# A change to a kernel

A Trainium2 kernel in raw Bass. Each change is traced through the code before it is run; then its result is given, and at the end why.

## The inputs

From the reference program:

~~~python
D_MODEL = 1024
BATCH = 1
SEQ = 512
DEPTH = 2
DEC_BATCH = 8
DEC_SEQ = 8
PAST_LEN = 4096
PAGE_SIZE = 128
D_MIX = D_MODEL
D_HALF = D_MIX // 2
LRU_HEADS = 8
LRU_HEAD_DIM = D_HALF // LRU_HEADS
LRU_CONV = 4
RG_C = 8.0
SC_CONV = 3
FFN_CONV = 3
D_FF = 2816
N_IN = 5 * D_HALF
EPS = 1e-6
kernel_name = "hybrid_rglru_shortconv_convffn_step"
_drawn_inputs = setup_inputs
def setup_inputs(seed: int = 0) -> dict:
    key = jax.random.key(seed)
    ks = iter(jax.random.split(key, 40))
    nrm = lambda shape, s: jax.random.normal(next(ks), shape, jnp.float32) * s
    d = {}
    d["x_prompt"] = nrm((BATCH, SEQ, D_MODEL), 1.0)
    d["x_sample"] = nrm((DEC_BATCH, DEC_SEQ, D_MODEL), 1.0)
    d["c_prompt"] = nrm((BATCH, D_MODEL), 1.0)
    d["c_sample"] = nrm((DEC_BATCH, D_MODEL), 1.0)
    d["state_lru_h"] = nrm((DEPTH, DEC_BATCH, D_HALF), 0.5)
    d["state_lru_conv"] = nrm((DEPTH, DEC_BATCH, LRU_CONV - 1, D_HALF), 0.5)
    d["state_sc_conv"] = nrm((DEPTH, DEC_BATCH, SC_CONV - 1, D_HALF), 0.5)
    d["state_ffn_conv"] = nrm((DEPTH, DEC_BATCH, FFN_CONV - 1, D_FF), 0.5)
    d["w_ada"] = nrm((DEPTH, D_MODEL, 6 * D_MODEL), 0.5 * D_MODEL ** -0.5)
    d["b_ada"] = nrm((DEPTH, 6 * D_MODEL), 0.01)
    d["norm1_g"] = 1.0 + nrm((DEPTH, D_MODEL), 0.01)
    d["norm2_g"] = 1.0 + nrm((DEPTH, D_MODEL), 0.01)
    d["w_in"] = nrm((DEPTH, D_MODEL, N_IN), D_MODEL ** -0.5)
    d["lru_conv_w"] = nrm((DEPTH, LRU_CONV, D_HALF), LRU_CONV ** -0.5)
    d["lru_conv_b"] = nrm((DEPTH, D_HALF), 0.01)
    d["lru_wa"] = nrm((DEPTH, LRU_HEADS, LRU_HEAD_DIM, LRU_HEAD_DIM), LRU_HEAD_DIM ** -0.5)
    d["lru_ba"] = nrm((DEPTH, D_HALF), 0.01)
    d["lru_wx"] = nrm((DEPTH, LRU_HEADS, LRU_HEAD_DIM, LRU_HEAD_DIM), LRU_HEAD_DIM ** -0.5)
    d["lru_bx"] = nrm((DEPTH, D_HALF), 0.01)
    u = jax.random.uniform(next(ks), (DEPTH, D_HALF), jnp.float32, 0.9, 0.999)
    a0 = u ** (1.0 / RG_C)
    d["lru_lambda"] = jnp.log(a0) - jnp.log1p(-a0)
    d["sc_conv_w"] = nrm((DEPTH, SC_CONV, D_HALF), SC_CONV ** -0.5)
    d["w_out"] = nrm((DEPTH, D_MIX, D_MODEL), D_MIX ** -0.5)
    d["ffn_w_up"] = nrm((DEPTH, D_MODEL, 2 * D_FF), D_MODEL ** -0.5)
    d["ffn_conv_w"] = nrm((DEPTH, FFN_CONV, D_FF), FFN_CONV ** -0.5)
    d["ffn_w_down"] = nrm((DEPTH, D_FF, D_MODEL), D_FF ** -0.5)
    d["final_g"] = 1.0 + nrm((D_MODEL,), 0.01)
    return d
def setup_inputs(seed=0):
    import zlib
    import numpy as np
    out = dict(_drawn_inputs(seed))
    spreads = {}
    factors = {'norm1_g': 3.772,
     'norm2_g': 26.719,
     'lru_ba': 43.319,
     'lru_bx': 30.467,
     'final_g': 31.062,
     'lru_conv_b': 4.554}
    for name, (base, spread) in spreads.items():
        noise = np.random.default_rng([zlib.crc32(name.encode()), seed]).standard_normal(out[name].shape)
        drawn = base * np.exp(spread * noise) if base else spread * noise
        out[name] = __import__('jax').numpy.asarray(drawn.astype(out[name].dtype))
    for name, factor in factors.items():
        out[name] = (out[name] * factor).astype(out[name].dtype)
    return out
~~~

## The kernel

This version passes the check below. Parts that the changes do not touch are left out, as marked.

~~~python
from contextlib import ExitStack
import concourse.bass as bass
from concourse import mybir
F32 = mybir.dt.float32
F32R = mybir.dt.float32r
ALU = mybir.AluOpType
ACT = mybir.ActivationFunctionType
P = 128
EPS = 1e-6
RG_C = 8.0
def hybrid_trunk_kernel(nc, a, o):
    L, D = a["w_ada"].shape[:2]
    SEQ = a["x_prompt"].shape[1]
    NB, TS = a["x_sample"].shape[:2]
    DH = a["lru_lambda"].shape[1]
    DFF = a["ffn_conv_w"].shape[2]
    HD = a["lru_wa"].shape[2]
    KX, KH, KF = D // P, DH // P, DFF // P
    HALF = (SEQ + NB * TS) // 2
    HP, HB = SEQ // 2, NB // 2
    HS = HALF - HP
    TOK = 2 * HALF
    PADS = 3
    SB0, SW = PADS + SEQ, PADS + TS
    PADW = SB0 + NB * SW
    NJ = 1 + NB
# ... lines 27 to 30 left out
    V_FW, V_SH, V_SLC, V_SSC, V_SF, V_SP, V_NSP, VN = 108, 174, 206, 302, 366, 718, 722, 726
    VT = [(0, 108, 4, 0), (1, 98, 4, 108), (2, 96, 4, 206), (3, 64, 4, 302),
          (4, 128, 5, 0), (5, 128, 5, 128), (6, 96, 5, 256)]
    N_LCS, N_SCS, N_HS, N_LCP, N_SCP, N_HP, N_FP, N_FS, NN = 0, 96, 160, 192, 204, 212, 216, 260, 612
    NST = [(0, 96), (96, 96), (192, 68), (260, 128), (388, 128), (516, 96)]
# ... lines 36 to 40 left out
    T_UP, T_DN = [28, 52, 76], [44, 68, 88]
    TL, PL = 96, 48
    MOD_SH1, MOD_G1, MOD_SH2, MOD_SC2, MOD_G2 = 0, 16, 24, 32, 40
    MOD_SC1 = 8
    with ExitStack() as ctx:
        def sb(name, shape, dt=F32):
            return ctx.enter_context(nc.sbuf_tensor(name, shape, dt))
        def sem(name):
            return ctx.enter_context(nc.semaphore(name))
        X = sb("X", [P, KX, 2, HALF])
        NH = sb("norm_hi", [P, KX, 2, HALF], F32R)
        NL = sb("norm_lo", [P, KX, 2, HALF], F32R)
        MH = sb("mid_hi", [P, 8, 2, HALF], F32R)
        ML = sb("mid_lo", [P, 8, 2, HALF], F32R)
        RAW = sb("w_raw", [P, 2, 8, 256])
        WH = sb("w_hi", [P, 2, 8, 256], F32R)
        WL = sb("w_lo", [P, 2, 8, 256], F32R)
        AW = sb("ada_w", [P, 2048])
        CT = sb("silu_c", [P, KX, 32])
        VEC = sb("vec", [P, L, VN])
        CUR = sb("vec_now", [P, VN])
        MOD = sb("mod", [P, 6 * KX, NJ])
        GS = sb("gain", [P, KX, NJ])
        BNEXT = sb("bias_next", [P, 16])
        ADS = sb("ada_rows", [P, 512])
        BLK = sb("gate_w", [P, 2, KH, P])
        IDN = sb("ident", [P, P])
        ONE = sb("ones", [P, P])
        AVG = sb("avg", [P, 1])
        EPST = sb("eps", [P, 1])
        STD = sb("std", [P, 6])
        RST = sb("rstd", [P, 6])
        FG = sb("final_gain", [P, KX])
        NS = sb("new_states", [P, NN])
        SMALL = sb("small", [P, 160])
        XTMP = sb("x_tmp", [P, 2, NST_])
        WORK = sb("work", [P, 15 * PADW])
        def wk(i):
            return WORK[:, i * PADW:(i + 1) * PADW]
        CIN = [wk(0), wk(1)]
        XC = [wk(2 + c) for c in range(KH)]
        Z = [wk(6 + c) for c in range(KH)]
        TR, TI, TT = wk(10), wk(11), wk(12)
        HID = [wk(13), wk(14)]
# ... lines 85 to 95 stand in the diff
        B_R, B_I, B_MISC, B_ADA = 4, 5, 6, 7
        def halves(t):
            return t[:, 0:TOK].rearrange("p (h n) -> p h n", h=2)
        def pr(t3):
            return t3[:, :, 0:HP]
        def sm(t3):
            return t3[:, :, HP:HALF].rearrange("p h (b t) -> p h b t", t=TS)
        def pp(t):
            return t[:, PADS:SB0].rearrange("p (h n) -> p h n", h=2)
        def spad(t):
            return t[:, SB0:PADW].rearrange("p (b n) -> p b n", b=NB)
        def sp4(t):
            return t[:, SB0:PADW].rearrange("p (h b n) -> p h b n", h=2, b=HB)[:, :, :, PADS:SW]
        def slot(s):
            return PS[:, 2 * s:2 * s + 2, 0:HALF]
        def perseq(v):
            return v.rearrange("p (h b u) -> p h b u", h=2, u=1).broadcast_to([P, 2, HB, TS])
        def token_tiles():
            return [(i, i // 2, (i % 2) * P, P) if i < 4 else (i, i - 4, HP, HS) for i in range(6)]
        tile_done = sem("tile_done")
        psum_free = [sem("psum_free0"), sem("psum_free1")]
        raw_full = [sem("raw_full0"), sem("raw_full1")]
        hi_done, lo_done = sem("hi_done"), sem("lo_done")
        ada_w_full, ada_slices = sem("ada_w_full"), sem("ada_slices")
        ada_rows_ready, ada_cols_done, mod_ready = sem("ada_rows_ready"), sem("ada_cols_done"), sem("mod_ready")
        blk_full, gate_done, gate_read, xc_ready = sem("blk_full"), sem("gate_done"), sem("gate_read"), sem("xc_ready")
        lru_act, m2_ready, scan_ready = sem("lru_act"), sem("m2_ready"), sem("scan_ready")
        conv_out, gelu_out = sem("conv_out"), sem("gelu_out")
        lru_prod, prod_hi, mid_ready = sem("lru_prod"), sem("prod_hi"), sem("mid_ready")
        norm_f, norm_hi, norm_ready = sem("norm_f"), sem("norm_hi_ready"), sem("norm_ready")
        x_ready, sq_ready, acc_ready = sem("x_ready"), sem("sq_ready"), sem("acc_ready")
        stat_done, std_ready, diag_ready, rs_done = sem("stat_done"), sem("std_ready"), sem("diag_ready"), sem("rs_done")
        ns_ready, ns_rows, ns_out = sem("ns_ready"), sem("ns_rows"), sem("ns_out")
        dve_step, act_step, pool_step = sem("dve_step"), sem("act_step"), sem("pool_step")
        c_in, v_in, x_in, ident_ready = sem("c_in"), sem("v_in"), sem("x_in"), sem("ident_ready")
        c_cols, c_sig, c_ready, v_cols, v_ready = sem("c_cols"), sem("c_sig"), sem("c_ready"), sem("v_cols"), sem("v_ready")
# ... lines 132 to 137 stand in the diff
            return l * TL + t + 5
        def read(l, t):
            return l * (TL // 2) + t // 2 + 2
        @block.sync
        def _(sp):
            for r, src in ((0, a["c_prompt"]), (8, a["c_sample"])):
                src = src.rearrange("b (k p) -> (b k) p", p=P)
                sp.dma_start(VROW[r:r + src.shape[0], 14, :], src).then_inc(c_in, 16)
            sp.dma_start(VROW[72:80, 14, :], a["final_g"].rearrange("(k p) -> k p", p=P)).then_inc(c_in, 16)
            sp.dma_start(XROW[:, 0:4, :], a["x_prompt"][0].rearrange("(a p) n -> p a n", p=P)).then_inc(x_in, 16)
# ... lines 148 to 153 stand in the diff
                sp.dma_start(RAW[:, s, 0:src.shape[1], :], src).then_inc(raw_full[s], 16)
            with sp.Fori(0, L) as l:
# ... lines 156 to 181 left out
        def _(pool):
# ... lines 183 to 190 left out
            def ada_load(n, l, r, k):
                chunk = l * KX + k
                pool.wait_ge(ada_slices, n + 1)
# ... lines 194 to 201 stand in the diff
                for m, w in enumerate(("lru_wa", "lru_wx")):
                    for q in range(2):
                        src = a[w][bass.ds(l, 1)].rearrange("o (c q) i j -> q i (o c) j", q=2)[q]
                        pool.dma_start(BLK[q * HD:(q + 1) * HD, m, :, q * HD:(q + 1) * HD], src).then_inc(blk_full, 16)
# ... lines 206 to 210 left out
        def _(pe):
            T = nc.tensor
# ... lines 213 to 237 stand in the diff
                pe.wait_ge(ada_rows_ready, m)
                for q in range(4):
                    last = T.transpose(PS[:, B_MISC, q * P:(q + 1) * P], ADS[:, q * P:(q + 1) * P], IDN[:])
                last.then_inc(ada_cols_done, 1)
            def norm_stats(m):
                pe.wait_ge(acc_ready, m)
                for i, h, t0, w in token_tiles():
                    last = T.matmul(PS[0:w, B_ADA, i:i + 1], ACC[:, h * HALF + t0:h * HALF + t0 + w], AVG[:],
                                    start=True, stop=True)
                last.then_inc(stat_done, 1)
# ... lines 248 to 265 stand in the diff
                    pe.wait_ge(x_ready, k - 1)
# ... lines 267 to 300 stand in the diff
                            T.matmul(PS[:, B_MISC, m * NST_:(m + 1) * NST_], BLK[:, m, c, :],
# ... lines 302 to 315 stand in the diff
                        for i, (c0, n) in enumerate(NST):
# ... lines 317 to 332 stand in the diff
                    last = T.transpose(PS[0:w, 2 * s + k // 4, (k % 4) * P:(k % 4 + 1) * P], X[:, k, h, t0:t0 + w], IDN[:])
                last.then_inc(y_cols, 1)
        @block.scalar
        def _(act):
# ... lines 337 to 354 left out
            def split(l, n, q=0):
                s = n % 2
                act.wait_ge(raw_full[s], l * (8 * PL) + q * 16 + 16 * (n // 2 + 1))
                act.wait_ge(tile_done, l * TL + q * 4 + (2 * n + 2))
                A(WH[:, s], RAW[:, s], ACT.Copy).then_inc(hi_done, 1)
            def ada_rows(m, first=False):
                act.wait_ge(ada_slices, m * 8 + 1)
                if not first:
                    act.wait_ge(ada_cols_done, m - 1)
                A(ADS[:], PS[:, B_ADA, :], ACT.Copy).then_inc(ada_rows_ready, 1)
            def std(m):
# ... lines 366 to 380 stand in the diff
                A(VEC[:, l, 366:718], PS[:, 5, 0:352], ACT.Copy).then_inc(v_ready, 1)
            act.wait_ge(v_ready, 2 * L)
            for l in range(L):
# ... lines 384 to 403 stand in the diff
                act.wait_ge(ns_out, l * (16 * len(NSO)) + 16)
                for c in range(KH):
                    act.wait_ge(tile_done, done(l, T_CS + c))
                    A(pp(Z[c]), pr(slot(c % 2)), ACT.Copy)
# ... lines 408 to 414 stand in the diff
                        act.wait_ge(scan_ready, l * 4 + c)
                    act.wait_ge(gate_done, l * 8 + (2 * c + 3))
                    for m, (row, b, v) in enumerate(((TR, B_R, V_BA), (TI, B_I, V_BX))):
                        bias = CUR[:, v + c:v + c + 1]
# ... lines 419 to 425 left out
                    A(TT[:, PADS:], TT[:, PADS:], ACT.Sqrt).then_inc(lru_act, 1)
                def sc_round(c):
                    act.wait_ge(psum_free[c % 2], read(l, T_BS + c))
# ... lines 429 to 434 stand in the diff
                sc_round(1)
                split(l, 8)
# ... lines 437 to 441 left out
                for c in range(KH):
# ... lines 443 to 445 left out
                    A(CIN[c % 2][:, PADS:PADS + TOK].rearrange("p (h n) -> p h n", h=2), slot(c % 2),
                      ACT.Gelu_apprx_tanh).then_inc(psum_free[c % 2], 1)
                    if c == 1:
                        split(l, 10)
                    act.wait_ge(lru_prod, l * 4 + (c + 1))
# ... lines 451 to 456 stand in the diff
                    square(l * 16 + 8, m)
# ... lines 458 to 464 stand in the diff
                    with act.Fori(0, K // 2) as q:
                        split(l, T_UP[g] // 2 + 1, q)
# ... lines 467 to 478 left out
                    nd = T_DN[g] // 2
                    split(l, nd + 1)
                    if g < 2:
# ... lines 482 to 508 stand in the diff
        def _(dve):
            V = nc.vector
# ... lines 511 to 520 left out
            def split(l, n, q=0):
                s = n % 2
                dve.wait_ge(hi_done, l * PL + q * 2 + (n + 1))
                V.tensor_tensor(WL[:, s], RAW[:, s], WH[:, s].bitcast(F32), ALU.subtract).then_inc(lo_done, 1)
            def low(dst_lo, src, hi, signal):
                V.tensor_tensor(dst_lo, src, hi.bitcast(F32), ALU.subtract).then_inc(signal, 1)
            def product(row, g2, g4, src, signal):
                V.tensor_tensor(pr(halves(row)), g2, pr(src), ALU.mult)
                V.tensor_tensor(sm(halves(row)), g4, sm(src), ALU.mult).then_inc(signal, 1)
            def modulation(m, c0, bias):
                dve.wait_ge(ada_cols_done, m)
                out = MOD[:, c0:c0 + 16, :].rearrange("p (g q) j -> p g q j", g=4)
# ... lines 533 to 549 stand in the diff
                    ins.then_inc(acc_ready, 1)
            def rstd(m):
                dve.wait_ge(std_ready, m)
                step(V.reciprocal(RST[:], STD[:]))
                V.tensor_tensor(DIAG, IDN[:].rearrange("p (u n) -> p u n", u=1).broadcast_to([P, 6, P]),
# ... lines 555 to 573 stand in the diff
                                       op0=ALU.mult, op1=ALU.add)
                tmp = XTMP[:, s].rearrange("p (h b t) -> p h b t", h=2, t=TS)
                V.tensor_tensor(tmp, sm(slot(s)), perseq(mod(1, NJ)), ALU.mult).then_inc(psum_free[s], 1)
# ... lines 577 to 582 left out
            def conv3(out, row, w):
                step(V.tensor_scalar(out[:, PADS:], row[:, PADS:], w(2), None, ALU.mult))
                for k in range(2):
                    ins = V.scalar_tensor_tensor(out=out[:, PADS:], in0=row[:, k + 1:PADW - 2 + k], scalar=w(k),
                                                 in1=out[:, PADS:], op0=ALU.mult, op1=ALU.add)
                    if k == 0:
                        step(ins)
                return ins
# ... lines 591 to 596 left out
            V.tensor_copy(FG[:], PS[:, B_MISC, 72:80]).then_inc(c_ready, 1)
            for k in range(KX):
# ... lines 599 to 611 stand in the diff
            step(V.tensor_tensor(Zs, E, Q, ALU.mult))
            step(V.tensor_tensor(Z2, Zs, Zs, ALU.mult))
# ... lines 614 to 617 left out
            for l in range(L):
                m0, q0 = M0[:, 4 * l:4 * l + 4], Q[:, 4 * l:4 * l + 4]
                step(V.tensor_scalar(m0, VEC[:, l, V_LAM:V_LAM + 4], -1.0, 0.0, ALU.mult, ALU.max))
                step(V.scalar_tensor_tensor(out=m0, in0=q0, scalar=2.0, in1=m0, op0=ALU.mult, op1=ALU.add))
# ... lines 622 to 635 stand in the diff
                nlcs = NS[:, N_LCS:N_LCS + 96].rearrange("p (b k c) -> p b k c", k=3, c=KH)
# ... lines 637 to 691 left out
                def short_conv(c):
                    s = c % 2
                    step(conv3(CIN[0], Z[c], lambda k: CUR[:, V_SW + 4 * k + c:V_SW + 4 * k + c + 1]))
                    dve.wait_ge(tile_done, done(l, T_BS + c))
                    product(HID[s], pp(CIN[0]), sp4(CIN[0]), slot(s), psum_free[s])
# ... lines 697 to 703 stand in the diff
                lru_scan(0)
                split(l, 6)
                c_times_h(3)
                lru_m2(1)
# ... lines 708 to 718 stand in the diff
                lru_scan(3)
# ... lines 720 to 729 left out
                for m in range(KX):
                    residual(done(l, T_WOUT + m), m % 2, X[:, m], lambda a_, b_, m=m: MOD[:, MOD_G1 + m, a_:b_],
# ... lines 732 to 737 stand in the diff
                    if m in (1, 3, 5):
                        split(l, 12 + m // 2)
# ... lines 740 to 776 stand in the diff
                        with dve.Fori(0, 2) as q:
# ... lines 778 to 786 left out
                            assert step.n == 4
                        step.base, step.n = base, at + 8
                    else:
                        V.tensor_copy(XTMP[:, 0, 0:1], NS[:, 0:1]).then_inc(ns_ready, 1)
                        split(l, nd + 1)
                        for m in range(KX):
                            residual(done(l, T_DN[g] + m), m % 2, X[:, m], lambda a_, b_, m=m: MOD[:, MOD_G2 + m, a_:b_],
                                     read(l, T_DN[g] + m), x_ready)
                            if m:
                                sum_square(l * 16 + 16, m - 1)
# ... lines 797 to 817 stand in the diff
        "state_ffn_conv", "w_ada", "b_ada", "norm1_g", "norm2_g", "w_in", "lru_conv_w", "lru_conv_b", "lru_wa",
        "lru_ba", "lru_wx", "lru_bx", "lru_lambda", "sc_conv_w", "w_out", "ffn_w_up", "ffn_conv_w", "ffn_w_down",
        "final_g"]
def kernel(**inputs):
# ... lines 822 to 829 left out
    L, DB, _, DH = inputs["state_lru_conv"].shape
    DFF = inputs["state_ffn_conv"].shape[3]
# ... lines 832 to 839 left out
~~~

## The check

Each version is built for the chip and then run in the instruction-level simulator with its race detector on. The run must end, and the outputs must be finite and agree with the reference within bounds. A version can fail by a data race, a semaphore race, a deadlock, NaN or inf, wrong values, a read of memory that it has not written, or a refusal by the build. The simulator fills memory that was never written with NaN and refuses most reads of bytes that still belong to an earlier tile. The race detector takes semaphore waits and drains, with what follows from them, as order. Queue order serves between TensorE's matmuls and transposes, except in the row-tile case below; on another engine it does not order a compute instruction's write after an earlier compute instruction's read, whatever the distance. It also counts as data races, when nothing orders them, two engines on one PSUM bank and 32-partition quadrant, reads included; two matmuls from different row tiles of one tiling mode into one bank and quadrant; and two Pool instructions in which different Q7 cores both read or both write the same 16 partitions, the cores being counted from each operand's start partition. A wait on an engine's compute instruction covers its earlier compute instructions. Most reads of SBUF or PSUM bytes last written under another tensor's name are refused, padding included.

## Change 1, to the kernel above

~~~diff
--- before.py
+++ after.py
@@ -85,11 +85,16 @@
         UC, GE = [wk(2), wk(3)], [wk(4), wk(5)]
         ACC = wk(14)[:, 0:TOK]
         SQ = [wk(11)[:, 0:TOK], wk(12)[:, 0:TOK]]
-        T1 = wk(5)[:, 0:TOK]
+        SQ0 = [NS[:, 0:TOK], CUR[:, 0:TOK]]
+        RSS = wk(4)[:, 0:TOK]
+        T1 = [wk(3)[:, 0:TOK], wk(5)[:, 0:TOK]]
         DIAG = WORK[:, 13 * PADW:13 * PADW + 6 * P].rearrange("p (i n) -> p i n", i=6)
         NSR = WORK[:, 7 * PADW:7 * PADW + 6 * P].rearrange("p (i n) -> p i n", i=6)
         XROW = WORK[:, 0:6 * D].rearrange("p (a n) -> p a n", a=6)
         VROW = WORK[:, 6 * D:6 * D + 15 * P].rearrange("p (a n) -> p a n", a=15)
+        RAWF = [RAW[:, i].rearrange("p k n -> p (k n)") for i in range(2)]
+        EARLY = [(AW[:], None), (RAWF[0], None), (RAWF[1], None), (WORK[:, 0:2048], None), (WORK[:, 2048:4096], None),
+                 (WORK[:, 4096:6144], None), (AW[:], 0), (WORK[:, 0:2048], 3)]
         YROW = [RAW[:, i // 2].rearrange("p k n -> p (k n)")[:, (i % 2) * D:(i % 2 + 1) * D] for i in range(4)] \
             + [AW[:, 0:D], AW[:, D:2 * D]]
         PS = ctx.enter_context(nc.psum_tensor("ps", [P, 8, 512], F32))
@@ -132,6 +137,8 @@
         x_cols, lam_e = sem("x_cols"), sem("lam_e")
         y_gain, y_cols, y_out = sem("y_gain"), sem("y_cols"), sem("y_out")
         y_rows = [sem("y_rows_act"), sem("y_rows_dve")]
+        early_full = [sem(f"early_full{k}") for k in range(KX)]
+        t1_ready, rs_copied, ns_read = sem("t1_ready"), sem("rs_copied"), sem("ns_read")
         NVEC = 16 * L
         block = ctx.enter_context(nc.Block())
         def done(l, t):
@@ -148,6 +155,14 @@
             xs = a["x_sample"].rearrange("b t n -> (b t) n")
             for h in range(2):
                 sp.dma_start(XROW[0:HS, 4 + h, :], xs[h * HS:(h + 1) * HS, :]).then_inc(x_in, 16)
+            ada0 = a["w_ada"][0].rearrange("(k p) c -> k p c", p=P)
+            for k, (dst, after) in enumerate(EARLY):
+                if k == 3:
+                    sp.wait_ge(x_cols, KX)
+                if after is not None:
+                    sp.wait_ge(ada_slices, after + 2)
+                sp.dma_start(dst, ada0[k, :, 0:2048]).then_inc(early_full[k], 16)
+            sp.wait_ge(ada_slices, 4)
             def load(p, s, src):
                 src = src.rearrange("o (k p) c -> p (o k) c", p=P)
                 sp.wait_ge(lo_done, p + 1)
@@ -194,8 +209,6 @@
                 pool.dma_start(AW[:], a["w_ada"].rearrange("l (k p) c -> (l k) p c", p=P)
                                [bass.ds(chunk, 1), :, r * 2048:(r + 1) * 2048]
                                .rearrange("o p c -> p (o c)")).then_inc(ada_w_full, 16)
-            with pool.Fori(0, KX) as k:
-                ada_load(k, 0, 0, k)
             pool.wait_ge(pool_step, 2)
             with pool.Fori(0, L) as l:
                 pool.wait_ge(gate_done, l * 8 + 1)
@@ -213,25 +226,45 @@
             pe.sem_inc(tile_done, 4)
             pe.sem_inc(ada_slices, 1)
             pe.sem_inc(gate_done, 1)
+            def chunk(i, s, k, xh, xl, start, stop):
+                r, c = i // 2, (i % 2) * P
+                for h in range(2):
+                    out = PS[:, 2 * s + h, 0:HALF]
+                    T.matmul(out, WH[:, r, k, c:c + P], xh[:, k, h, :], start=start, stop=False)
+                    T.matmul(out, WH[:, r, k, c:c + P], xl[:, k, h, :], start=False, stop=False)
+                    last = T.matmul(out, WL[:, r, k, c:c + P], xh[:, k, h, :], start=False, stop=stop)
+                return last
             def tile(pair, i, xh, xl, order, ready=None):
-                s, r, c = i % 2, i // 2, (i % 2) * P
                 if i % 2 == 0:
-                    pe.wait_ge(lo_done, pair + (r + 3))
-                pe.wait_ge(psum_free[s], pair + (r + 1))
+                    pe.wait_ge(lo_done, pair + (i // 2 + 3))
+                pe.wait_ge(psum_free[i % 2], pair + (i // 2 + 1))
                 for j, k in enumerate(order):
                     if ready is not None:
                         pe.wait_ge(ready[0], ready[1] + (j + 1))
-                    for h in range(2):
-                        out = PS[:, 2 * s + h, 0:HALF]
-                        T.matmul(out, WH[:, r, k, c:c + P], xh[:, k, h, :], start=(j == 0), stop=False)
-                        T.matmul(out, WH[:, r, k, c:c + P], xl[:, k, h, :], start=False, stop=False)
-                        last = T.matmul(out, WL[:, r, k, c:c + P], xh[:, k, h, :], start=False,
-                                        stop=(j == len(order) - 1))
+                    last = chunk(i, i % 2, k, xh, xl, j == 0, j == len(order) - 1)
                 last.then_inc(tile_done, 1)
+            def first_quad(pair, ready, rs):
+                for k in range(KX):
+                    pe.wait_ge(norm_ready, ready + (k + 1))
+                    for i in range(4):
+                        if k == 0:
+                            if i % 2 == 0:
+                                pe.wait_ge(lo_done, pair + (i // 2 + 3))
+                            if i < 2:
+                                pe.wait_ge(psum_free[i], pair + 1)
+                            if i == 3:
+                                pe.wait_ge(rs_copied, rs)
+                        last = chunk(i, i, k, NH, NL, k == 0, k == KX - 1)
+                        if k == KX - 1:
+                            last.then_inc(tile_done, 1)
             def ada_slice(n, k):
-                pe.wait_ge(ada_w_full, n * 16 + 16)
+                src = EARLY[k][0] if n is None else AW
+                if n is None:
+                    pe.wait_ge(early_full[k], 16)
+                else:
+                    pe.wait_ge(ada_w_full, (n - KX) * 16 + 16)
                 for g in range(4):
-                    last = T.matmul(PS[32 * g:32 * g + 32, B_ADA, :], CT[:, k, :], AW[:, g * 512:(g + 1) * 512],
+                    last = T.matmul(PS[32 * g:32 * g + 32, B_ADA, :], CT[:, k, :], src[:, g * 512:(g + 1) * 512],
                                     start=(k == 0), stop=(k == KX - 1))
                 last.then_inc(ada_slices, 1)
             def ada_turn(m):
@@ -248,18 +281,11 @@
             def norm_spread(m):
                 pe.wait_ge(diag_ready, m)
                 for i, h, t0, w in token_tiles():
-                    last = T.matmul(PS[:, 4 + h, t0:t0 + w], ONE[0:w, :], DIAG[0:w, i, 0:w], start=True, stop=True)
+                    last = T.matmul(PS[:, 6 + h, t0:t0 + w], ONE[0:w, :], DIAG[0:w, i, 0:w], start=True, stop=True)
                 last.then_inc(rs_done, 1)
             pe.wait_ge(ident_ready, 4)
             pe.wait_ge(c_in, 48)
             T.transpose(PS[:, B_MISC, 0:80], VROW[0:80, 14, :], IDN[0:80, 0:80]).then_inc(c_cols, 1)
-            pe.wait_ge(v_in, 16 * NVEC)
-            for l in range(L):
-                if l:
-                    pe.wait_ge(v_ready, 2 * l)
-                for i, n, b, c in VT:
-                    last = T.transpose(PS[:, b, c:c + n], VROW[0:n, 7 * l + i, :], IDN[0:n, 0:n])
-                last.then_inc(v_cols, 1)
             pe.wait_ge(x_in, 48)
             for k in range(KX):
                 if k >= 2:
@@ -267,34 +293,48 @@
                 for i, h, t0, w in token_tiles():
                     last = T.transpose(PS[:, 2 * (k % 2) + h, t0:t0 + w], XROW[0:w, i, k * P:(k + 1) * P], IDN[0:w, 0:w])
                 last.then_inc(x_cols, 1)
+            norm_stats(1)
             pe.wait_ge(c_ready, 1)
+            pe.wait_ge(std_ready, 1)
             for k in range(KX):
-                ada_slice(k, k)
+                ada_slice(None, k)
+                if k == 3:
+                    pe.wait_ge(v_in, 16 * NVEC)
+                    for l in range(L):
+                        if l:
+                            pe.wait_ge(v_ready, 2 * l)
+                        for i, n, b, c in VT:
+                            last = T.transpose(PS[:, b, c:c + n], VROW[0:n, 7 * l + i, :], IDN[0:n, 0:n])
+                        last.then_inc(v_cols, 1)
             ada_turn(1)
+            pe.wait_ge(mod_ready, 1)
+            norm_spread(1)
             with pe.Fori(0, L) as l:
-                pe.wait_ge(ada_rows_ready, l * 3 + 1)
-                norm_stats(l * 2 + 1)
-                norm_spread(l * 2 + 1)
-                for t in range(T_UP[0]):
+                first_quad(l * PL, l * 16, l * 2 + 1)
+                for t in range(4, T_UP[0]):
                     if t < T_WOUT:
-                        tile(l * PL + t // 4 * 2, t % 4, NH, NL, range(KX), (norm_ready, l * 16) if t == 0 else None)
+                        tile(l * PL + t // 4 * 2, t % 4, NH, NL, range(KX))
                     else:
                         tile(l * PL + t // 4 * 2, t % 4, MH, ML, [4, 5, 6, 7, 0, 1, 2, 3],
                              (mid_ready, l * 30) if t == T_WOUT else None)
-                    if t in (8, 20):
-                        ada_turn(l * 3 + (2 if t == 8 else 3))
-                    if not 8 <= t < 12:
-                        i, k = (0, t) if t < 8 else (1, t - 12) if t < 20 else (2, t - 20)
-                        if k == 0:
-                            pe.wait_ge(ada_rows_ready, l * 3 + (i + 1))
-                        ada_slice(l * 24 + (8 + 8 * i + k), k)
+                    if t in (12, 20):
+                        if t == 12:
+                            pe.wait_ge(gate_read, l * 8 + 4)
+                        ada_turn(l * 3 + (2 if t == 12 else 3))
+                    i, k = (t - 4) // 8, (t - 4) % 8
+                    if t == 4:
+                        pe.wait_ge(psum_free[1], l * PL + 3)
+                    if k == 0:
+                        pe.wait_ge(ada_rows_ready, l * 3 + (i + 1))
+                    ada_slice(l * 24 + (8 + 8 * i + k), k)
                     if t in (9, 11, 13, 15):
                         c = (t - 9) // 2
                         pe.wait_ge(xc_ready, l * 4 + (c + 1))
                         if c == 0:
                             pe.wait_ge(blk_full, l * 64 + 64)
-                            pe.wait_ge(mod_ready, l * 3 + 2)
                         else:
+                            if c == 2:
+                                pe.wait_ge(mod_ready, l * 3 + 2)
                             pe.wait_ge(gate_read, l * 8 + 2 * c)
                         for m, b in ((0, B_R), (1, B_I)):
                             T.matmul(PS[:, b, :], BLK[:, m, c, :], XC[c][:, PADS:SB0], start=True, stop=True)
@@ -302,14 +342,20 @@
                                      spad(XC[c])[:, :, PADS:SW], start=True, stop=True).then_inc(gate_done, 1)
                 pe.wait_ge(ada_rows_ready, l * 3 + 4)
                 norm_stats(l * 2 + 2)
-                ada_turn(l * 3 + 4)
+                pe.wait_ge(mod_ready, l * 3 + 3)
                 norm_spread(l * 2 + 2)
+                first_quad(l * PL + T_UP[0] // 2, l * 16 + 8, l * 2 + 2)
                 made = 8
                 for g, K in enumerate(GROUPS):
-                    with pe.Fori(0, K // 2) as q:
+                    with pe.Fori(1 if g == 0 else 0, K // 2) as q:
                         for i in range(4):
-                            tile(l * PL + q * 2 + T_UP[g] // 2, i, NH, NL, range(KX),
-                                 (norm_ready, l * 16 + 8) if g == 0 and i == 0 else None)
+                            tile(l * PL + q * 2 + T_UP[g] // 2, i, NH, NL, range(KX))
+                    if g == 0:
+                        ada_turn(l * 3 + 4)
+                    with pe.Fori(0, 2 if g < 2 else 1) as q:
+                        for i in range(4):
+                            tile(l * PL + q * 2 + T_DN[g] // 2, i, MH, ML, range(K),
+                                 (mid_ready, l * 30 + made) if i == 0 else None)
                     if g == 2:
                         pe.wait_ge(ns_ready, l + 1)
                         pe.wait_ge(mod_ready, l * 3 + 4)
@@ -317,16 +363,16 @@
                             last = T.transpose(PS[0:n, B_MISC if i < 4 else B_R, (i % 4) * P:(i % 4 + 1) * P],
                                                NS[:, c0:c0 + n], IDN[:])
                         last.then_inc(ns_rows, 1)
-                    with pe.Fori(0, 2) as q:
                         for i in range(4):
-                            tile(l * PL + q * 2 + T_DN[g] // 2, i, MH, ML, range(K),
-                                 (mid_ready, l * 30 + made) if i == 0 else None)
+                            tile(l * PL + T_DN[g] // 2 + 2, i, MH, ML, range(K))
                     made += K
-            norm_stats(2 * L + 1)
+                norm_stats(l * 2 + 3)
+                pe.wait_ge(ns_read, l * 6 + 6)
+                norm_spread(l * 2 + 3)
             for i, h, t0, w in token_tiles():
-                s = i % 2
-                if i >= 2:
-                    pe.wait_ge(y_rows[s], i // 2)
+                s = i % 3
+                if i >= 3:
+                    pe.wait_ge(y_rows[(i - 3) % 2], (i - 3) // 2 + 1)
                 for k in range(KX):
                     if i == 0:
                         pe.wait_ge(y_gain, k + 1)
@@ -366,15 +412,22 @@
                 act.wait_ge(stat_done, m)
                 A(STD[:, 0:4], PS[:, B_ADA, 0:4], ACT.Sqrt, bias=EPST[:])
                 A(STD[0:HS, 4:6], PS[0:HS, B_ADA, 4:6], ACT.Sqrt, bias=EPST[0:HS, :]).then_inc(std_ready, 1)
-            def norm_round(n):
+            def square(n, m, sq=SQ):
+                act.wait_ge(x_ready, n + (m + 1))
+                A(halves(sq[m % 2]), X[:, m], ACT.Square).then_inc(sq_ready, 1)
+            def norm_round(m, n, sh):
+                act.wait_ge(t1_ready, n + 1)
+                A(halves(RSS), PS[:, 6:8, 0:HALF], ACT.Copy).then_inc(rs_copied, 1)
                 for k in range(KX):
+                    act.wait_ge(t1_ready, n + (k + 1))
+                    A(pr(NH[:, k]), pr(halves(T1[k % 2])), ACT.Identity, scale=GS[:, k, 0:1], bias=MOD[:, sh + k, 0:1])
                     act.wait_ge(norm_f, n + (k + 1))
-                    A(NH[:, k], halves(HID[k % 2]), ACT.Copy).then_inc(norm_hi, 1)
-            def square(n, m):
-                act.wait_ge(x_ready, n + (m + 1))
-                A(halves(SQ[m % 2]), X[:, m], ACT.Square).then_inc(sq_ready, 1)
+                    A(NH[:, k, :, HP:HALF], halves(HID[k % 2])[:, :, HP:HALF], ACT.Copy).then_inc(norm_hi, 1)
             act.wait_ge(c_cols, 1)
             A(SMALL[:, 0:72], PS[:, B_MISC, 0:72], ACT.Sigmoid).then_inc(c_sig, 1)
+            for k in range(KX):
+                square(0, k, SQ0)
+            std(1)
             for l in range(L):
                 act.wait_ge(v_cols, l + 1)
                 A(VEC[:, l, 0:366], PS[:, 4, 0:366], ACT.Copy).then_inc(v_ready, 1)
@@ -384,20 +437,17 @@
                 A(SMALL[:, 80 + 4 * l:84 + 4 * l], VEC[:, l, V_LAM:V_LAM + 4], ACT.Abs).then_inc(act_step, 1)
             act.wait_ge(act_step, L)
             A(SMALL[:, 88:96], SMALL[:, 80:88], ACT.Exp, scale=-1.0).then_inc(lam_e, 1)
-            for k in range(KX):
-                square(0, k)
             ada_rows(1, first=True)
             with act.Fori(0, L) as l:
                 split(l, 0)
-                std(l * 2 + 1)
-                norm_round(l * 16)
+                norm_round(l * 2 + 1, l * 16, MOD_SH1)
                 split(l, 1)
                 for c in range(KH):
                     act.wait_ge(tile_done, done(l, c))
                     if c >= 2:
                         act.wait_ge(xc_ready, l * 4 + (c - 1))
-                    A(pp(CIN[c % 2]), pr(slot(c % 2)), ACT.Copy)
-                    A(sp4(CIN[c % 2]), sm(slot(c % 2)), ACT.Copy).then_inc(psum_free[c % 2], 1)
+                    A(pp(CIN[c % 2]), pr(slot(c)), ACT.Copy)
+                    A(sp4(CIN[c % 2]), sm(slot(c)), ACT.Copy).then_inc(psum_free[c % 2], 1)
                     if c == 1:
                         split(l, 2)
                 split(l, 3)
@@ -408,7 +458,6 @@
                     A(sp4(Z[c]), sm(slot(c % 2)), ACT.Copy).then_inc(psum_free[c % 2], 1)
                     if c == 1:
                         split(l, 4)
-                ada_rows(l * 3 + 2)
                 split(l, 5)
                 def gates(c):
                     if c:
@@ -429,6 +478,7 @@
                     A(MH[:, 4 + c], halves(HID[c % 2]), ACT.Copy).then_inc(prod_hi, 1)
                 gates(0)
                 split(l, 6)
+                ada_rows(l * 3 + 2)
                 gates(1)
                 split(l, 7)
                 sc_round(0)
@@ -451,6 +501,7 @@
                     A(MH[:, c], halves(HID[c % 2]), ACT.Copy).then_inc(prod_hi, 1)
                 ada_rows(l * 3 + 3)
                 split(l, 11)
+                act.preload_act_table(ACT.Sqrt)
                 for m in range(KX):
                     if m == 7:
                         ada_rows(l * 3 + 4)
@@ -458,7 +509,7 @@
                     if m in (1, 3, 5):
                         split(l, 12 + m // 2)
                 std(l * 2 + 2)
-                norm_round(l * 16 + 8)
+                norm_round(l * 2 + 2, l * 16 + 8, MOD_SH2)
                 made = 0
                 for g, K in enumerate(GROUPS):
                     act.preload_act_table(ACT.Gelu_apprx_tanh)
@@ -482,27 +533,30 @@
                         for n in range(nd + 2, nd + 5):
                             split(l, n)
                     else:
-                        act.wait_ge(ns_rows, l + 1)
-                        for i, (c0, n) in enumerate(NST):
-                            A(NSR[0:n, i, :], PS[0:n, B_MISC if i < 4 else B_R, (i % 4) * P:(i % 4 + 1) * P], ACT.Copy)\
-                                .then_inc(act_step, 1)
-                        act.wait_ge(act_step, l * 6 + (L + 6))
+                        act.preload_act_table(ACT.Sqrt)
+                        for m in range(KX):
+                            square(l * 16 + 16, m)
+                            if m in (1, 3):
+                                split(l, nd + 2 + m // 2)
+                            if m == 4:
+                                act.wait_ge(ns_rows, l + 1)
+                                for i, (c0, n) in enumerate(NST):
+                                    A(NSR[0:n, i, :], PS[0:n, B_MISC if i < 4 else B_R, (i % 4) * P:(i % 4 + 1) * P],
+                                      ACT.Copy).then_inc(ns_read, 1)
+                        std(l * 2 + 3)
+                        act.wait_ge(ns_read, l * 6 + 6)
                         for name, i, r, n, r0 in NSO:
                             dst = o["new_" + name][bass.ds(l, 1)]
                             dst = dst.rearrange("o b (c p) -> (o b c) p", p=P) if len(dst.shape) == 3 else \
                                 dst.rearrange("o b k (c p) -> (o b k c) p", p=P)
                             act.dma_start(dst[r0:r0 + n], NSR[r:r + n, i, :]).then_inc(ns_out, 16)
-                        for m in range(KX):
-                            square(l * 16 + 16, m)
-                            if m in (1, 3):
-                                split(l, nd + 2 + m // 2)
                     made += K
-            std(2 * L + 1)
             for i, h, t0, w in token_tiles():
+                s = i % 3
                 if i % 2 == 0:
                     act.wait_ge(y_cols, i + 1)
                     act.wait_ge(diag_ready, 2 * L + 1)
-                    A(YROW[i][0:w].rearrange("p (b n) -> p b n", b=2), PS[0:w, 0:2, :], ACT.Copy,
+                    A(YROW[i][0:w].rearrange("p (b n) -> p b n", b=2), PS[0:w, 2 * s:2 * s + 2, :], ACT.Copy,
                       scale=RST[0:w, i:i + 1]).then_inc(y_rows[0], 1)
             act.wait_ge(ns_out, 16 * L * len(NSO) + 16)
         @block.vector
@@ -533,17 +587,16 @@
                 src = PS[:, B_MISC, :].rearrange("p (q g j) -> p g q j", q=4, g=4)[:, :, :, 0:NJ]
                 b = bias.rearrange("p (g q u) -> p g q u", g=4, u=1).broadcast_to([P, 4, 4, NJ])
                 V.tensor_tensor(out, src, b, ALU.add).then_inc(mod_ready, 1)
-                dve.wait_ge(mod_ready, m)
             def gains(c0, v):
                 step(V.tensor_scalar(GS[:], MOD[:, c0:c0 + KX, :], 1.0, None, ALU.add))
                 g = CUR[:, v:v + KX].rearrange("p (k u) -> p k u", u=1).broadcast_to([P, KX, NJ])
                 step(V.tensor_tensor(GS[:], GS[:], g, ALU.mult))
-            def sum_square(n, m):
+            def sum_square(n, m, sq=SQ):
                 dve.wait_ge(sq_ready, n + (m + 1))
                 if m == 0:
-                    ins = V.tensor_copy(ACC, SQ[0])
+                    ins = V.tensor_copy(ACC, sq[0])
                 else:
-                    ins = V.tensor_tensor(ACC, ACC, SQ[m % 2], ALU.add)
+                    ins = V.tensor_tensor(ACC, ACC, sq[m % 2], ALU.add)
                 if m < KX - 1:
                     step(ins)
                 else:
@@ -555,19 +608,24 @@
                                 RST[:].rearrange("p (i u) -> p i u", u=1).broadcast_to([P, 6, P]),
                                 ALU.mult).then_inc(diag_ready, 1)
             def normalise(m, n, sh):
-                def lows(k):
+                def scaled(k):
+                    rs = PS[:, 6:8, 0:HALF] if k == 0 else halves(RSS)
+                    V.tensor_tensor(halves(T1[k % 2]), X[:, k], rs, ALU.mult).then_inc(t1_ready, 1)
+                    dve.wait_ge(t1_ready, n + (k + 1))
+                dve.wait_ge(rs_done, m)
+                scaled(0)
+                for k in range(KX):
+                    f, t = halves(HID[k % 2]), halves(T1[k % 2])
+                    V.tensor_tensor(sm(f), sm(t), perseq(GS[:, k, 1:NJ]), ALU.mult)
+                    step(V.tensor_scalar(pr(f), pr(t), GS[:, k, 0:1], MOD[:, sh + k, 0:1], ALU.mult, ALU.add))
+                    V.tensor_tensor(sm(f), sm(f), perseq(MOD[:, sh + k, 1:NJ]), ALU.add).then_inc(norm_f, 1)
+                    if 0 < k < KX - 1:
+                        scaled(k + 1)
                     dve.wait_ge(norm_hi, n + (k + 1))
                     low(NL[:, k], halves(HID[k % 2]), NH[:, k], norm_ready)
-                dve.wait_ge(rs_done, m)
-                for k in range(KX):
-                    f = halves(HID[k % 2])
-                    step(V.tensor_tensor(halves(T1), X[:, k], PS[:, 4:6, 0:HALF], ALU.mult))
-                    V.tensor_scalar(pr(f), pr(halves(T1)), GS[:, k, 0:1], MOD[:, sh + k, 0:1], ALU.mult, ALU.add)
-                    step(V.tensor_tensor(sm(f), sm(halves(T1)), perseq(GS[:, k, 1:NJ]), ALU.mult))
-                    V.tensor_tensor(sm(f), sm(f), perseq(MOD[:, sh + k, 1:NJ]), ALU.add).then_inc(norm_f, 1)
-                    if k:
-                        lows(k - 1)
-                lows(KX - 1)
+                    if k == 0:
+                        dve.wait_ge(rs_copied, m)
+                        scaled(1)
             def residual(wait, s, xm, mod, free, signal=None):
                 dve.wait_ge(tile_done, wait)
                 V.scalar_tensor_tensor(out=pr(xm), in0=pr(slot(s)), scalar=mod(0, 1), in1=pr(xm),
@@ -599,13 +657,10 @@
                 dve.wait_ge(x_cols, k + 1)
                 V.tensor_copy(X[:, k], slot(k % 2)).then_inc(x_ready, 1)
                 if k:
-                    sum_square(0, k - 1)
-            sum_square(0, KX - 1)
-            for row in CIN + [TR, TI]:
-                step(V.memset(row[:, 0:PADS], 0.0))
-            for row in Z + [TR, TI]:
-                step(V.memset(spad(row)[:, :, 0:PADS], 0.0))
+                    sum_square(0, k - 1, SQ0)
+            sum_square(0, KX - 1, SQ0)
             dve.wait_ge(lam_e, 1)
+            rstd(1)
             E, Zs, Z2, Q, M0 = (SMALL[:, c:c + 8] for c in (88, 96, 104, 112, 120))
             step(V.tensor_scalar(Q, E, 2.0, None, ALU.add))
             step(V.reciprocal(Q, Q))
@@ -622,14 +677,19 @@
                 step(V.tensor_scalar(VEC[:, l, V_SP:V_SP + 4], m0, RG_C, None, ALU.mult))
                 step(V.tensor_scalar(VEC[:, l, V_NSP:V_NSP + 4], m0, -RG_C, None, ALU.mult))
             modulation(1, MOD_SH1, VEC[:, 0, 0:16])
+            dve.wait_ge(ada_slices, KX + 1)
+            for row in CIN + [TR, TI]:
+                step(V.memset(row[:, 0:PADS], 0.0))
+            for row in Z + [TR, TI]:
+                step(V.memset(spad(row)[:, :, 0:PADS], 0.0))
             before = step.n
             with dve.Fori(0, L) as l:
                 step.base, step.n = l * DVE_STEPS + before, 0
                 after = l * -1 + (L - 1)
                 step(V.tensor_copy(CUR[:], VEC[:, bass.ds(l, 1), :].rearrange("p o n -> p (o n)")))
+                dve.wait_ge(mod_ready, l * 3 + 1)
                 gains(MOD_SC1, V_N1)
                 split(l, 0)
-                rstd(l * 2 + 1)
                 normalise(l * 2 + 1, l * 16, MOD_SH1)
                 split(l, 1)
                 slc = CUR[:, V_SLC:V_SLC + 96].rearrange("p (b k c) -> p b k c", k=3, c=KH)
@@ -697,7 +757,6 @@
                     dve.wait_ge(prod_hi, l * 30 + (c + 1))
                     low(ML[:, 4 + c], halves(HID[s]), MH[:, 4 + c], mid_ready)
                 c_times_h(0)
-                modulation(l * 3 + 2, 16, CUR[:, 16:32])
                 c_times_h(1)
                 lru_m2(0)
                 c_times_h(2)
@@ -708,11 +767,12 @@
                 lru_scan(1)
                 split(l, 7)
                 short_conv(0)
+                modulation(l * 3 + 2, 16, CUR[:, 16:32])
                 short_conv(1)
                 split(l, 8)
                 lru_m2(2)
+                short_conv(2)
                 lru_scan(2)
-                short_conv(2)
                 short_conv(3)
                 split(l, 9)
                 lru_m2(3)
@@ -732,6 +792,7 @@
                              read(l, T_WOUT + m), x_ready)
                     if m == 0:
                         modulation(l * 3 + 3, 32, CUR[:, 32:48])
+                        dve.wait_ge(mod_ready, l * 3 + 3)
                         gains(MOD_SC2, V_N2)
                     else:
                         sum_square(l * 16 + 8, m - 1)
@@ -740,37 +801,44 @@
                 sum_square(l * 16 + 8, KX - 1)
                 step(V.tensor_copy(BNEXT[:], VEC[:, bass.ds(after, 1), 0:16].rearrange("p o n -> p (o n)")))
                 rstd(l * 2 + 2)
-                modulation(l * 3 + 4, MOD_SH1, BNEXT[:])
                 normalise(l * 2 + 2, l * 16 + 8, MOD_SH2)
                 ssf = CUR[:, V_SF:V_SF + 352].rearrange("p (b k m) -> p b k m", k=2, m=KF)
                 nfs = NS[:, N_FS:N_FS + 352].rearrange("p (b k m) -> p b k m", k=2, m=KF)
                 nfp = NS[:, N_FP:N_FP + 44].rearrange("p (k m) -> p k m", m=KF)
+                def up_quad(g, q, made, v_slot):
+                    split(l, T_UP[g] // 2 + 1, q)
+                    for e in range(2):
+                        row = CIN[e]
+                        ch = bass.ds(q * 2 + (made + e), 1)
+                        step(V.tensor_copy(spad(row)[:, :, 1:3], ssf[:, :, :, ch].rearrange("p b k o -> p b (k o)")))
+                        dve.wait_ge(psum_free[e], l * PL + q * 2 + (T_UP[g] // 2 + 2))
+                        V.tensor_copy(nfp[:, :, ch].rearrange("p k o -> p (k o)"), row[:, SB0 - 2:SB0])
+                        V.tensor_copy(nfs[:, :, :, ch].rearrange("p b k o -> p b (k o)"), spad(row)[:, :, SW - 2:SW])
+                        conv3(UC[e], row, lambda k: CUR[:, bass.ds(q * 2 + (V_FW + KF * k + made + e), 1)])\
+                            .then_inc(conv_out, 1)
+                    split(l, T_UP[g] // 2 + 2, q)
+                    for e in range(2):
+                        dve.wait_ge(tile_done, l * TL + q * 4 + (T_UP[g] + 2 + e + 5))
+                        dve.wait_ge(gelu_out, l * KF + q * 2 + (made + e + 1))
+                        product(HID[e], pp(GE[e]), sp4(GE[e]), slot(v_slot + e), psum_free[e])
+                        dve.wait_ge(prod_hi, l * 30 + q * 2 + (8 + made + e + 1))
+                        mid = bass.ds(q * 2 + e, 1)
+                        low(ML[:, mid].rearrange("p o h n -> p (o h) n"), halves(HID[e]),
+                            MH[:, mid].rearrange("p o h n -> p (o h) n"), mid_ready)
                 made = 0
                 for g, K in enumerate(GROUPS):
-                    base, at = step.base, step.n
-                    with dve.Fori(0, K // 2) as q:
+                    base, at, first = step.base, step.n, 0
+                    if g == 0:
+                        up_quad(0, 0, 0, 2)
+                        first = 1
+                        assert step.n == at + UP_STEPS
+                    with dve.Fori(first, K // 2) as q:
                         step.base, step.n = base + at + q * UP_STEPS, 0
-                        split(l, T_UP[g] // 2 + 1, q)
-                        for e in range(2):
-                            row = CIN[e]
-                            ch = bass.ds(q * 2 + (made + e), 1)
-                            step(V.tensor_copy(spad(row)[:, :, 1:3], ssf[:, :, :, ch].rearrange("p b k o -> p b (k o)")))
-                            dve.wait_ge(psum_free[e], l * PL + q * 2 + (T_UP[g] // 2 + 2))
-                            V.tensor_copy(nfp[:, :, ch].rearrange("p k o -> p (k o)"), row[:, SB0 - 2:SB0])
-                            V.tensor_copy(nfs[:, :, :, ch].rearrange("p b k o -> p b (k o)"), spad(row)[:, :, SW - 2:SW])
-                            conv3(UC[e], row, lambda k: CUR[:, bass.ds(q * 2 + (V_FW + KF * k + made + e), 1)])\
-                                .then_inc(conv_out, 1)
-                        split(l, T_UP[g] // 2 + 2, q)
-                        for e in range(2):
-                            dve.wait_ge(tile_done, l * TL + q * 4 + (T_UP[g] + 2 + e + 5))
-                            dve.wait_ge(gelu_out, l * KF + q * 2 + (made + e + 1))
-                            product(HID[e], pp(GE[e]), sp4(GE[e]), slot(e), psum_free[e])
-                            dve.wait_ge(prod_hi, l * 30 + q * 2 + (8 + made + e + 1))
-                            mid = bass.ds(q * 2 + e, 1)
-                            low(ML[:, mid].rearrange("p o h n -> p (o h) n"), halves(HID[e]),
-                                MH[:, mid].rearrange("p o h n -> p (o h) n"), mid_ready)
+                        up_quad(g, q, made, 0)
                         assert step.n == UP_STEPS, step.n
                     step.base, step.n = base, at + UP_STEPS * (K // 2)
+                    if g == 0:
+                        modulation(l * 3 + 4, MOD_SH1, BNEXT[:])
                     nd = T_DN[g] // 2
                     if g < 2:
                         base, at = step.base, step.n
@@ -797,21 +865,20 @@
                             if m in (1, 3):
                                 split(l, nd + 2 + m // 2)
                         sum_square(l * 16 + 16, KX - 1)
+                        rstd(l * 2 + 3)
                     made += K
                 assert step.n == DVE_STEPS, step.n
             step.base, step.n = L * DVE_STEPS + before, 0
             for k in range(KX):
                 V.tensor_scalar(X[:, k], X[:, k], FG[:, k:k + 1], None, ALU.mult).then_inc(y_gain, 1)
-            dve.wait_ge(std_ready, 2 * L + 1)
-            V.reciprocal(RST[:], STD[:]).then_inc(diag_ready, 1)
-            dve.wait_ge(diag_ready, 2 * L + 1)
             for i, h, t0, w in token_tiles():
+                s = i % 3
                 if i % 2:
                     dve.wait_ge(y_cols, i + 1)
-                    V.tensor_scalar(YROW[i][0:w].rearrange("p (b n) -> p b n", b=2), PS[0:w, 2:4, :],
+                    V.tensor_scalar(YROW[i][0:w].rearrange("p (b n) -> p b n", b=2), PS[0:w, 2 * s:2 * s + 2, :],
                                     RST[0:w, i:i + 1], None, ALU.mult).then_inc(y_rows[1], 1)
 UP_STEPS = 6
-DVE_STEPS = 196
+DVE_STEPS = 180
 _OUT = ["y_prompt", "y_sample", "new_lru_h_p", "new_lru_conv_p", "new_sc_conv_p", "new_ffn_conv_p",
         "new_lru_h_s", "new_lru_conv_s", "new_sc_conv_s", "new_ffn_conv_s"]
 _INS = ["x_prompt", "x_sample", "c_prompt", "c_sample", "state_lru_h", "state_lru_conv", "state_sc_conv",
~~~

### Trace

1. Hunks in order.
- Aliases: `SQ0` on NS and CUR, `RSS` = wk(4), `T1` = wk(3), wk(5), `EARLY` on AW, RAW and WORK[0:6144].
- New semaphores `early_full`, `t1_ready`, `rs_copied`, `ns_read`.
- SP loads the first eight ada chunks; Pool loses that loop.
- PE: `chunk`, `first_quad` (slots 0 to 3, all eight banks), `ada_w_full` count shifted by KX, `norm_spread` moved to banks 6 and 7, VT transposes inside the early ada loop, ada schedule shifted, end-of-layer norm inside the loop, output slots `i % 3`.
- ACT: new `norm_round`, early squares, `slot(c)`, `ada_rows(l*3+2)` later, NSR copies on `ns_read`.
- DVE: the `mod_ready` wait leaves `modulation`, new `normalise`, memsets moved, `up_quad`, `DVE_STEPS` 180.

2. Step count. The old `normalise` had 2 steps per k, the new one has 1, since `scaled` waits on `t1_ready`. That is 8 fewer per call, two calls per layer: 196 − 16 = 180. Moving `rstd` inside the loop keeps two per layer. The constant agrees.

3. Early loads. PADW = 515 + 8·11 = 603. k=3 waits `x_cols` 8, so PE has read XROW (WORK[0:6144]). `ada_slices` starts at 1, so slice k done gives k+2. k=6 (AW, after 0) waits 2 and k=7 (after 3) waits 5. `sp.wait_ge(ada_slices, 4)` covers slices 1 and 2 on RAW. Pool's first `ada_load` would be n=8, waiting `ada_slices` 9; PE then waits (8−8)·16+16 = 16. The memsets wait `ada_slices` 9. VROW starts at 6144, clear of the early chunks.

4. Does the early `rstd(1)` overwrite VROW? DIAG is WORK[7839:8607] and VROW is WORK[6144:8064], so rows 13 and 14 overlap. ACC (8442 onward) also overlaps DIAG, and `std_ready` covers that. `rstd(1)` follows `dve.wait_ge(lam_e, 1)`, which follows ACT's `v_cols` waits for both layers. The VT transposes are complete by then. That is also why SQ0 avoids wk(11) and wk(12). SQ0 reuse: square k waits `x_ready` k+1. The DVE copy of X[k] is issued after `sum_square(k-2)`, so the wait covers it.

5. Bank 7 at the start. `norm_stats(1)` writes it, and slices wait `std_ready` 1. `norm_spread(1)` waits `mod_ready` 1, which follows `ada_turn(1)` and `ada_rows(1)`. Banks 6 and 7 are both free.

6. `first_quad` against the spread. DVE's `scaled(0)` reads banks 6 and 7. ACT copies them after `t1_ready` n+1. Tile i=2 (banks 4, 5) needs no spread wait. Tile i=3 waits `rs_copied`. Banks 4 and 5 were last read by the VEC copies (covered via `lam_e`, `diag_ready`), later by gate reads, by DVE's product from slot 2 in the first up quad (`psum_free`) or, bank 4 alone, by NSR copies (`ns_read`). For layer 1, `psum_free[i]` ≥ 49 = `read(0, 94)` = 47+2, which agrees.

7. T1 and HID rotation. `scaled(k+1)` overwrites T1[(k+1)%2], read by ACT in round k−1; DVE waited `norm_hi` n+k at the end of trip k−1, covering that read. DVE's own reads of T1 precede the `norm_f` instruction that ACT waited on. HID[k%2] was read by `low(k-2)`; the `t1_ready` wait inside `scaled(k)` comes after it and covers it. For k=2, `scaled(2)` is in trip 1, after `low(0)`. DIAG on HID[0] is released by `rs_done`.

8. Tiles 4 onward. Tile 4 (slot 0) waits `psum_free[0]` ≥ 3, which is ACT's copy of c=2, later than c=0. The slice at t=4 writes bank 7 after `psum_free[1]` ≥ 3, the copy of `slot(3)`. Slice n runs 8..31 over t=4..27, eight per group.

9. Bank 6 in the LRU phase. Gates c=0 (t=9) and c=1 (t=11) write it. `ada_turn(2)` at t=12 waits `gate_read` 4 and `ada_rows_ready` 2. ACT issues `ada_rows(2)` after `gates(0)`, needing slices through t=11 (value 17), and the slice at t=11 precedes the gate matmul. No cycle there. Gates c=2 (t=13) wait `mod_ready` 2.

10. Can `modulation(2)` be reached? On DVE it follows `short_conv(0)`, which waits tile `T_BS`. Tiles 0–3 are LRU input, then `T_CS`, then h; the value of `T_BS` is left out. ACT's order places `sc_round(0)` after `split(l, 7)` and before `split(l, 8)`, and its `Gelu` loop (tiles 16–19) later, which puts `T_BS` at 12. Tile 12 is issued before `ada_turn(2)` and needs `lo_done` ≥ 9 for pair 6; `short_conv(0)` also waits `prod_hi` from `sc_round(0)`. On ACT that follows `gates(1)` and `split(7)` (`tile_done` 16, tile 11). All of this is reachable before t=13's gate. `short_conv(1)` needs tile 13, issued before the gate wait. `short_conv(2)` needs tile 14, after the c=2 gate, which needs `gate_read` 4 and `mod_ready` 2, both earlier. No deadlock.

11. Removed `mod_ready` wait. Modulations 1 and 3 have explicit waits, and the wait on 3 precedes `gains`. MOD_G1 from modulation 2 is read by later residuals, after many steps. Modulation 4 writes MOD[0:16], last read by `normalise(1)`, ACT's `norm_round(1)` and `gains`, long covered. Next layer waits l·3+1 = 4.

12. Second norm. `norm_stats(2)` waits `ada_rows_ready` 4 for bank 7; the spread waits `mod_ready` 3 and `diag_ready`. In the first up quad ACT reads slots 0 and 1, DVE reads slots 2 and 3 through `v_slot` 2, incrementing `psum_free[e]` as before. In q=1, tile 0 waits `psum_free[0]` ≥ 14+2+1 = 17, which is DVE's product of q=0 and implies ACT's earlier copy. DVE's wait 14+2 = 16 is met by ACT's copy only, as the product follows it. `ada_turn(4)` writes bank 6 after q=3, long after the slot 3 read. DVE runs `modulation(4)` after its up loop, and PE reaches `ada_turn(4)` without needing it. RSS and T1 alias GE and UC[1], rewritten after tiles that wait `norm_ready` 16.

13. Layer end. NS transposes come after down tiles 88–91 and wait `ns_ready`, raised before the residuals. ACT copies at m=4, after `square(4)`, needing tile 92, which PE issues after the transposes. NSR is WORK[4221:4989], wk(7) and part of wk(8), clear of SQ. The spread waits `ns_read` 6. Layer 1 writes Z after `ns_out`; the remaining NSR reuse waits are in lines left out.

14. Output. After the last layer, `norm_spread(5)` writes banks 6 and 7 unread. Slots 0–2 use banks 0–5. Banks 4 and 5 are covered by `ns_read`; 0–3 by `y_gain`. i=3 waits `y_rows[0]` 1, i=4 `y_rows[1]` 1, i=5 `y_rows[0]` 2 (tile 2). ACT reads RST after `diag_ready` 5. DVE reads RST after the step in `rstd(5)`. The `y_gain` writes to X follow `sum_square`, covering ACT's squares.

15. Operands. ACT writes float32r through Identity with pointer scale and bias; both engines apply the same affine, and `low` takes the remainder, so rounding differences cancel. GS and MOD reach ACT through `t1_ready`, issued after `gains`.

16. No traced fault stands. The riskiest new access is `first_quad`'s tile 3 overwriting banks 6 and 7, closed by `pe.wait_ge(rs_copied, rs)`. The version is expected to pass; a race in omitted lines is the residual risk.

Verdict before the run: it passes the check (chance of passing: 66 in 100).

### Result

The version failed with a data race.

~~~text
RaceCondition: Single-core race (core 0)
WRITE(x_tmp) without proper synchronization with prior op WRITE(x_tmp) which is DVE instruction #598, but this WRITE is only synchronized with DVE instructions through #597.
Prior Instruction I-7090 : DVE TensorCopy out=[dt.float32@x_tmp_set:[[128, 128], [1, 1]]] in=[dt.float32@new_states_set:[[612, 128], [1, 1]]]  update:S[ns_ready]++1
Current Instruction I-7099 : DVE TensorTensor out=[dt.float32@x_tmp_set:[[128, 128], [1, 64]]] in=[dt.float32@ps_set+256:[[4096, 128], [512, 2], [1, 32]], dt.float32@mod_set+361:[[432, 128], [1, 8], [0, 8]]] op=AluOpType.mult  update:S[psum_free0]++1
~~~

## Trying a fix

The message puts DVE #598, the `V.tensor_copy(XTMP[:, 0, 0:1], NS[:, 0:1])` that raises `ns_ready`, against the write of `tmp` in `residual` for m=0, which has slot 0 and raises `psum_free0`. Both write `x_tmp` element 0; DVE is synchronised only through #597. Before, PE waited on `ns_ready` ahead of the last group's down tiles, so the `tile_done` wait in `residual` covered the copy. The change moved the first four down tiles ahead of `pe.wait_ge(ns_ready, l + 1)`, so tile 88 can finish without the copy, and queue order does not replace that link. DVE itself must wait for its copy before reusing `XTMP`. A wait right there keeps the new PE order. No other printed write leans on that link: later NS writes follow `acc_ready` and `std_ready`, behind the transposes.

~~~diff
--- before.py
+++ after.py
@@ -857,4 +857,5 @@
                     else:
                         V.tensor_copy(XTMP[:, 0, 0:1], NS[:, 0:1]).then_inc(ns_ready, 1)
+                        dve.wait_ge(ns_ready, l + 1)
                         split(l, nd + 1)
                         for m in range(KX):
~~~

The copy raises `ns_ready` once per layer, so `l + 1` counts exactly this copy, and the next increment comes after the wait. DVE waits only on its own earlier instruction, so no cycle arises, and `DVE_STEPS` stays 180 because `step` is not used. The race stopped the run at the end of a layer; the moved end-of-layer norm, the next layer and the rotated output slots may still hide a fault, though their waits recount correctly. Chance of passing: 82 in 100.

The patched version passed the check.

The pass confirms that the wait orders the copy before the `XTMP` write of the first residual, and that the end-of-layer norm, the next layer and the output slots hide no fault the check sees; the patched version was not run on a chip. The race is cured. The new PE order stays, while DVE now holds `split(l, nd + 1)` until its one-element copy has completed.

## Why change 1 failed

The rule comes from the check: on an engine other than TensorE, a later write to the same bytes needs order from a semaphore wait or a drain, or from what follows from them, since issue order does not supply it.

Harm on a chip is not settled. The Trainium skill, "VectorE: DVE Perf Modes", reports stale data for a read after a write, which one intervening op removed. This case is a write after a write with at least two ops between.

The trace in hindsight. Step 13 stood on the place and passed it: "NS transposes come after down tiles 88–91 and wait `ns_ready`, raised before the residuals." It took "before" from DVE issue order and never asked what else `pe.wait_ge(ns_ready, l + 1)` had ordered in its old position. Step 1 does not list that move, and no step names `XTMP`.

All the deciding lines were printed: the copy into `XTMP[:, 0, 0:1]`, `tmp = XTMP[:, s]` in `residual`, and the PE hunk. Following the waits between the two writes shows that neither passes through `ns_ready`: `hi_done` in `split(l, nd + 1)` rests on `tile_done` 2·45+2 = 92, which is tile 87, and the residual's own wait rests on tile 88.

Step 16, "No traced fault stands", named the wrong risk, and it placed the residual risk in omitted lines although the race stood in printed ones.

To carry over. When a semaphore wait moves later on one engine, list what the signalling instruction and the ones before it on its engine read and write, even where the signaller is a dummy carrier. Then check whether a later conflicting access to those bytes, on any engine and the signaller's own included, was ordered only through the work that used to follow that wait.
